# A change to a kernel

A Trainium2 kernel in Tile. Each change is traced through the code before it is run; then its result is given, and at the end why.

## The inputs

From the reference program:

~~~python
D_MODEL = 1024
BATCH = 1
SEQ = 256
DEPTH = 1
MIX_DIM = D_MODEL
HEAD_DIM = 64
ATTN_DIM = MIX_DIM // 2
N_ATTN_HEADS = ATTN_DIM // HEAD_DIM
POOL_DIM = MIX_DIM - ATTN_DIM
POOL_WINDOWS = (2, 4, 8, 16)
N_POOL_GROUPS = len(POOL_WINDOWS)
POOL_GROUP_DIM = POOL_DIM // N_POOL_GROUPS
Q_BLOCK = 128
IN_DIM = POOL_DIM + 3 * ATTN_DIM + N_ATTN_HEADS
N_EXPERT_GROUPS = 4
EXPERTS_PER_GROUP = 8
TOP_K = 2
D_EXPERT = D_MODEL // 2
PLE_DIM = 256
EPS = 1e-6
kernel_name = "hybrid_pool_fox_hmoe_ple"
_drawn_inputs = setup_inputs
def setup_inputs(seed: int = 0) -> dict:
    key = jax.random.key(seed)
    ks = jax.random.split(key, 24)
    L, D, H = DEPTH, D_MODEL, N_ATTN_HEADS
    G, E, F = N_EXPERT_GROUPS, EXPERTS_PER_GROUP, D_EXPERT
    nrm = lambda k, shape, fan_in: jax.random.normal(k, shape, jnp.float32) * (fan_in ** -0.5)
    gain = lambda k, shape: 1.0 + 0.02 * jax.random.normal(k, shape, jnp.float32)
    return {
        "x": jax.random.normal(ks[0], (BATCH, SEQ, D), jnp.float32),
        "p": jax.random.normal(ks[1], (L, BATCH, SEQ, PLE_DIM), jnp.float32),
        "g_mix": gain(ks[2], (L, D)),
        "w_in": nrm(ks[3], (L, D, IN_DIM), D),
        "b_f": jnp.linspace(1.0, 4.0, H, dtype=jnp.float32)[None, :] + 0.1 * jax.random.normal(ks[4], (L, H), jnp.float32),
        "w_pool": nrm(ks[5], (L, N_POOL_GROUPS, POOL_GROUP_DIM, POOL_GROUP_DIM), POOL_GROUP_DIM),
        "s_pool": gain(ks[6], (L, POOL_DIM)),
        "w_out": nrm(ks[7], (L, MIX_DIM, D), MIX_DIM),
        "g_ffn": gain(ks[8], (L, D)),
        "w_grp": nrm(ks[9], (L, D, G), D),
        "b_grp": 0.01 * jax.random.normal(ks[10], (L, G), jnp.float32),
        "w_rt": nrm(ks[11], (L, D, G * E), D),
        "b_rt": 0.01 * jax.random.normal(ks[12], (L, G * E), jnp.float32),
        "w_e_gate": nrm(ks[13], (L, G, E, D, F), D),
        "w_e_up": nrm(ks[14], (L, G, E, D, F), D),
        "w_e_down": nrm(ks[15], (L, G, E, F, D), F),
        "g_ple": gain(ks[16], (L, D)),
        "w_ple_gate": nrm(ks[17], (L, D, D), D),
        "w_ple_proj": nrm(ks[18], (L, PLE_DIM, D), PLE_DIM),
        "g_final": gain(ks[19], (D,)),
    }
def setup_inputs(seed=0):
    import zlib
    import numpy as np
    out = dict(_drawn_inputs(seed))
    spreads = {}
    factors = {'s_pool': 2.706,
     'b_grp': 8.0,
     'b_rt': 17.559,
     'g_ple': 64.0,
     'g_final': 8.009,
     'g_ffn': 3.869}
    for name, (base, spread) in spreads.items():
        noise = np.random.default_rng([zlib.crc32(name.encode()), seed]).standard_normal(out[name].shape)
        drawn = base * np.exp(spread * noise) if base else spread * noise
        out[name] = __import__('jax').numpy.asarray(drawn.astype(out[name].dtype))
    for name, factor in factors.items():
        out[name] = (out[name] * factor).astype(out[name].dtype)
    return out
~~~

## The kernel

This version passes the check below. Parts that the changes do not touch are left out, as marked.

~~~python
from contextlib import ExitStack
import concourse.bass as bass
import concourse.tile as tile
from concourse import mybir
from concourse.masks import make_identity
from concourse._compat import with_exitstack
F32 = mybir.dt.float32
F32R = mybir.dt.float32r
BF = mybir.dt.bfloat16
I32 = mybir.dt.int32
U32 = mybir.dt.uint32
AF = mybir.ActivationFunctionType
ALU = mybir.AluOpType
AX = mybir.AxisListType
# ... lines 15 to 19 left out
def layer_kernel(ctx, tc, x, p, g_mix, w_in, b_f, w_pool, s_pool, w_out, g_ffn, w_grp, b_grp,
# ... lines 21 to 24 left out
    NE, CAP = 32, 32
    const = ctx.enter_context(tc.tile_pool(name="const", bufs=1))
    big = ctx.enter_context(tc.tile_pool(name="big", bufs=1))
    wk = ctx.enter_context(tc.tile_pool(name="wk", bufs=1))
    st = ctx.enter_context(tc.tile_pool(name="st", bufs=1))
    psA = ctx.enter_context(tc.tile_pool(name="psA", bufs=2, space=PSUM))
    psB = ctx.enter_context(tc.tile_pool(name="psB", bufs=4, space=PSUM))
    def acc(name):
        return psA.tile([128, 512], F32, tag="acc", name=name)
    def tb_(name):
        return psA.tile([128, 512], F32, tag="t", name=name)
    def bankB(name):
        return psB.tile([128, 512], F32, tag="b", name=name)
    def region(i, name, dt=F32):
        return big.tile([128, 2048], dt, tag=f"R{i}", name=name)
# ... lines 40 to 43 left out
    def quarter(i, name, dt=F32):
        return big.tile([128, 1024], dt, tag=f"Q{i}", name=name)
# ... lines 46 to 48 left out
    def by_cols(i, name, c0):
        ws = []
        for ch in range(2):
            w = region(i + ch, f"{name}{ch}").rearrange("p (k c) -> p k c", k=8)
            nc.sync.dma_start(w, win_v[:, :, c0 + 256 * ch:c0 + 256 * ch + 256])
            ws.append(w)
        return ws
    w_v = [t for kh in range(2) for t in halves((f"{8 + kh}a", f"{8 + kh}b"), f"w_v{kh}", 4)[0]]
# ... lines 57 to 74 left out
    BD = region(7, "BD")
# ... lines 76 to 90 left out
    for mh in range(4):
        w = region(16 + mh, f"w_o{mh}").rearrange("p (m d) -> p m d", m=2)
        nc.sync.dma_start(w, wo_v[:, 2 * mh:2 * mh + 2, :])
        w_o.append(w)
# ... lines 95 to 98 left out
    def rsqrt_steps(dst, sa, sb, name):
        t = st.tile([128, 3], F32, tag="rs", bufs=3, name=name)
        v, w, z = (t[:, i:i + 1] for i in range(3))
        if sb is None:
            nc.vector.tensor_scalar(v, sa, EPS, None, op0=ALU.add)
        else:
            nc.vector.tensor_scalar(v, sa, EPS, sb, op0=ALU.add, op1=ALU.add)
        yield
        nc.vector.tensor_scalar(z.bitcast(I32), v.bitcast(I32), -0.5, float(0x5F3759DF), op0=ALU.mult, op1=ALU.add)
        yield
        nc.vector.scalar_tensor_tensor(w, z, z, v, op0=ALU.mult, op1=ALU.mult)
        yield
        nc.vector.scalar_tensor_tensor(w, w, -10.0 / 3.0, w, op0=ALU.add, op1=ALU.mult)
        yield
        nc.vector.scalar_tensor_tensor(z, w, 5.0, z, op0=ALU.add, op1=ALU.mult)
        yield
        nc.vector.scalar_tensor_tensor(w, z, z, v, op0=ALU.mult, op1=ALU.mult)
        yield
        nc.vector.scalar_tensor_tensor(z, w, -64.0 / 3.0, z, op0=ALU.add, op1=ALU.mult)
        yield
        nc.vector.tensor_scalar(dst, z, -27.0 / 1024.0, None, op0=ALU.mult)
    def run(*steps):
        steps = list(steps)
        while steps:
            steps = [g for g in steps if next(g, run) is not run]
    def rsqrt(*args):
        run(rsqrt_steps(*args))
    def sumsq(dst, src, name):
        junk = wk.tile([128, src.shape[1]], BF, tag="b", bufs=2, name=name)
        return nc.scalar.activation(junk, src, AF.Square, scale=D ** -0.5, accum_out=dst)
    pin = tc.keep_in_program_order
    def split(dst, src, parts=1, pin=lambda i: i):
        a = src.shape[1] if len(src.shape) == 3 else 1
        hi, lo = (dst[:, z * 1024:(z + 1) * 1024].rearrange("p (a b) -> p a b", a=a) for z in range(2))
        if a == 1:
            hi, lo = hi[:, 0, :], lo[:, 0, :]
        for i in range(parts):
            n = src.shape[1] // parts
            r = slice(i * n, (i + 1) * n)
            pin(nc.scalar.copy(hi[:, r], src[:, r]))
            pin(nc.vector.tensor_tensor(lo[:, r], src[:, r], hi[:, r].bitcast(F32), op=ALU.subtract))
        return hi, lo
    pieces = []
    for k2 in range(4):
        pieces.append((f"v{k2}", w_v[k2]))
    POOL_ORDER = (3, 2, 1, 0)
    for nm, w, order in (("u", w_u, POOL_ORDER), ("q", w_q, range(4)), ("k", w_k, range(4))):
        for m in order:
            pieces.append((f"{nm}{m}", w[m // 2][:, :, (m % 2) * 128:(m % 2) * 128 + 128]))
    for m in range(8):
        pieces.append((f"o{m}", w_o[m // 2][:, m % 2, :]))
    ready = {}
    nsplit = [0]
    def split_upto(n, pin=lambda i: i):
        while nsplit[0] < min(n, len(pieces)):
            i = nsplit[0]
            nm, src = pieces[i]
            ready[nm] = split(region(2 + i % 3, "sp_" + nm, F32R), src, 2 if i == 0 else 1, pin)
# ... lines 157 to 168 left out
    for s in range(4):
        nc.vector.tensor_reduce(rsel[:, s:s + 1], id4[:, :, s, :], axis=AX.XY, op=ALU.add)
# ... lines 171 to 174 left out
    for i in range(2):
        for s in range(4):
            o = 4 * i + 8 * s
            nc.vector.tensor_reduce(hsel[:, i, s:s + 1], ident[:, o:o + 100:33], axis=AX.X, op=ALU.add)
# ... lines 179 to 199 left out
    aTh = region(0, "aTh", F32R).rearrange("p (k t) -> p k t", k=8)
    aTl = region(1, "aTl", F32R).rearrange("p (k t) -> p k t", k=8)
    def x_transposes(tb, kh):
        pt = (tb_ if kh else acc)(f"at{tb}{kh}")
        for k4 in range(4):
            nc.tensor.transpose(pt[:, k4 * 128:(k4 + 1) * 128], X[:, tb, 4 * kh + k4::8], ident)
        return pt.rearrange("p (k t) -> p k t", k=4), wk.tile([128, 4, 128], F32, tag="a", bufs=3, name=f"a32{tb}{kh}")
    def x_gain(ats, tb, kh):
        pt, a32 = ats[tb, kh]
        nc.vector.tensor_tensor(a32, pt, gm[:, 4 * kh:4 * kh + 4, None].to_broadcast([128, 4, 128]), op=ALU.mult)
    def x_split(ats, tb, kh, eng=nc.vector):
        r = (slice(None), slice(4 * kh, 4 * kh + 4), slice(tb * 128, (tb + 1) * 128))
        nc.scalar.copy(aTh[r], ats[tb, kh][1])
        eng.tensor_tensor(aTl[r], ats[tb, kh][1], aTh[r].bitcast(F32), op=ALU.subtract)
# ... lines 214 to 223 left out
    spin = tb_("spin")
    for i in range(8):
        nc.tensor.matmul(spin[:, 0:128], lhsT=ones, rhs=ones, start=True, stop=True)
    ats = {(tb, kh): x_transposes(tb, kh) for kh in range(2) for tb in range(2)}
# ... lines 228 to 243 left out
    ss1 = st.tile([128, 2], F32, name="ss1")
# ... lines 245 to 249 left out
    nc.scalar.copy(wfs[:, :, 0, :], wf)
    nc.vector.tensor_tensor(wfs[:, :, 1, :], wf, wfs[:, :, 0, :].bitcast(F32), op=ALU.subtract)
# ... lines 252 to 258 left out
    U = big.tile([128, 1024], F32, tag="R5b", name="U").rearrange("p (m t) -> p m t", m=4)
    for tb in range(2):
        nc.scalar.activation(V[:, tb, :], ps_v[tb], AF.Copy, scale=r1[:, tb:tb + 1])
    psf = tb_("ps_f")
# ... lines 263 to 266 left out
    psb = tb_("ps_b")
    nc.tensor.matmul(psb[:, :44], lhsT=ones[0:1, :], rhs=rows, start=True, stop=True)
    split_upto(6)
    dg = wk.tile([128, 2, 128], F32, tag="k", bufs=3, name="dg")
    for tb in range(2):
        nc.vector.tensor_scalar(dg[:, tb, :], ident, r1[:, tb:tb + 1], None, op0=ALU.mult)
    fT = wk.tile([16, T], F32, tag="k", bufs=3, name="fT")
# ... lines 274 to 276 left out
    QK = region(6, "QK").rearrange("p (z m t) -> p z m t", z=2, m=4)
    qT, kT = QK[:, 0], QK[:, 1]
    def feature_block(nm, m):
        ps = bankB(f"ps_{nm}{m}")
        wh, wl = ready[f"{nm}{m}"]
        for k in range(8):
            mm3(ps[:, :T], (wh[:, k, :], wl[:, k, :]), (aTh[:, k, :], aTl[:, k, :]), k == 0, k == 7)
        split_upto(nsplit[0] + 1)
        return ps
    def evacuate(ps, dst, m, scl=1.0):
        nc.vector.scalar_tensor_tensor(dst[:, m, :], ps[:, :T], scl, rB, op0=ALU.mult, op1=ALU.mult)
    cTh = [quarter(z, f"cTh{z}", F32R).rearrange("p (m t) -> p m t", m=4) for z in range(2)]
    cTl = [quarter(2, "cTl0", F32R).rearrange("p (m t) -> p m t", m=4)]
    def pool_group(g):
        u, src = U[:, g, :], U[:, g, :]
        for lv in range(g + 1):
            n = 1 << lv
            dst = BD[:, 512 + 256 * (lv % 2):768 + 256 * (lv % 2)]
            nc.gpsimd.tensor_copy(dst[:, 0:n], src[:, 0:n])
            nc.gpsimd.tensor_tensor(dst[:, n:T], src[:, n:T], src[:, 0:T - n], op=ALU.add)
            src = dst
        nc.gpsimd.tensor_tensor(src[:, 0:16], src[:, 0:16], ramp[:, g, :], op=ALU.mult)
        nc.gpsimd.tensor_scalar(src, src, 1.0 / WINDOWS[g], None, op0=ALU.mult)
        nc.gpsimd.tensor_tensor(u, src, u, op=ALU.subtract)
    def pool_map(g):
        ps = bankB(f"ps_y{g}")
        nc.tensor.matmul(ps[:, :T], lhsT=wpl[:, g, :], rhs=U[:, g, :], start=True, stop=True)
        nc.scalar.activation(cTh[0][:, g, :], ps[:, :T], AF.Copy, scale=sp[:, g:g + 1])
        nc.vector.scalar_tensor_tensor(cTl[0][:, g, :], ps[:, :T], sp[:, g:g + 1],
                                       cTh[0][:, g, :].bitcast(F32), op0=ALU.mult, op1=ALU.subtract)
    ps = [feature_block("u", POOL_ORDER[i]) for i in range(2)]
    pss = tb_("ps_s")
    nc.tensor.transpose(pss[:, 0:4], sprow, ident[0:4, 0:4])
    psr = tb_("ps_r")
    for tb in range(2):
        nc.tensor.matmul(psr[:, tb * 128:(tb + 1) * 128], lhsT=ones, rhs=dg[:, tb, :], start=True, stop=True)
    rB = wk.tile([128, T], F32, tag="k", bufs=3, name="rB")
# ... lines 314 to 316 left out
    for i in range(2):
        evacuate(ps[i], U, POOL_ORDER[i])
        pool_group(POOL_ORDER[i])
    LF = wk.tile([128, 2, 4, 32], F32, tag="k", bufs=3, name="LF")
    nc.gpsimd.memset(LF, 0.0)
    warm = st.tile([1, 1], F32, name="warm")
    psz = tb_("ps_z")
    for tb in range(2):
# ... lines 325 to 327 left out
    fz = st.tile([128, 2, 8], F32, name="fz")
    for tb in range(2):
        nc.vector.scalar_tensor_tensor(fz[:, tb, :], psz[:, tb * 8:tb * 8 + 8], r1[:, tb:tb + 1],
                                       bB[:, 0:8], op0=ALU.mult, op1=ALU.add)
    fe = st.tile([128, 2, 8], F32, name="fe")
    nc.vector.scalar_tensor_tensor(fe, fz, -1.0, fz, op0=ALU.mult, op1=ALU.min)
    fm = st.tile([128, 2, 8], F32, name="fm")
    nc.vector.tensor_scalar(fm, fz, 0.0, None, op0=ALU.min)
    nc.scalar.activation(fe, fe, AF.Exp)
    ps = feature_block("u", POOL_ORDER[2])
    evacuate(ps, U, POOL_ORDER[2])
# ... lines 339 to 341 left out
    ps = feature_block("u", POOL_ORDER[3])
    evacuate(ps, U, POOL_ORDER[3])
# ... lines 344 to 349 left out
    ps = feature_block("q", 0)
    evacuate(ps, qT, 0, HD ** -0.5)
    psc = tb_("ps_c")
# ... lines 353 to 356 left out
    chi = wk.tile([128, T], F32R, tag="k", bufs=3, name="chi")
    nc.scalar.copy(chi, psc[:, :T])
    chi = chi.bitcast(F32)
    clo, cpart = BD[:, 1024:1280], BD[:, 1280:1536]
    nc.vector.tensor_tensor(clo, psc[:, :T], chi, op=ALU.subtract)
    def bias_rows(name, tag, hi, lo, one):
        c = wk.tile([128, T], F32R, tag=tag, name=name)
        nc.vector.tensor_scalar(cpart, clo, lo, one, op0=ALU.mult, op1=ALU.add)
        nc.vector.scalar_tensor_tensor(c, chi, hi, cpart, op0=ALU.mult, op1=ALU.add)
# ... lines 366 to 368 left out
    for m in range(1, 4):
        ps = feature_block("q", m)
        evacuate(ps, qT, m, HD ** -0.5)
        if m < 3:
            i = m - 1
            clhs.append(bias_rows(f"clhs{i}", f"c{m}", hsel[:, i, 1:2], hsel[:, i, 3:4], hone[:, i:i + 1]))
    def scores(hp):
        S = [acc(f"S{2 * hp + s}") for s in range(2)]
# ... lines 377 to 390 left out
        for s in range(2):
            nmx = st.tile([128, 2], F32, tag="nmx", bufs=4, name=f"nmx{2 * hp + s}")
            nc.vector.tensor_reduce(nmx[:, 0:1], S[s][:, 0:128], axis=AX.X, op=ALU.max, negate=True)
            nc.vector.tensor_reduce(nmx[:, 1:2], S[s][:, 128:384], axis=AX.X, op=ALU.max, negate=True)
            nmxs.append(nmx)
        for s in range(2):
            Pm = wk.tile([128, 384], F32, tag="a", bufs=3, name=f"P{2 * hp + s}")
            rsum = st.tile([128, 2], F32, tag="rsum", bufs=4, name=f"rsum{2 * hp + s}")
# ... lines 399 to 402 left out
            Ps.append(Pm)
            rsums.append(rsum)
        for s in range(2):
            Pm = Ps[s]
            rinv = st.tile([128, 2], F32, tag="rinv", bufs=4, name=f"rinv{2 * hp + s}")
# ... lines 408 to 411 left out
    def p_transposes(hp, Ps):
        pts = []
        for s in range(2):
            pt = tb_(f"pt{2 * hp + s}")
            for b in range(3):
                nc.tensor.transpose(pt[:, b * 128:(b + 1) * 128], Ps[s][:, b * 128:(b + 1) * 128], ident)
            PT = wk.tile([128, 384], F32, tag="b", bufs=2, name=f"PT{2 * hp + s}")
            nc.scalar.copy(PT, pt[:, :384])
            pts.append(PT)
        return pts
    def values(hp, pts):
        if hp == 0:
            cTl.append(big.tile([128, 1024], F32R, tag="R5b", name="cTl1").rearrange("p (m t) -> p m t", m=4))
        po = tb_(f"pv{hp}")
# ... lines 426 to 432 left out
        nc.scalar.copy(cTh[1][:, hp, :], po[:, :T])
        nc.vector.tensor_tensor(cTl[1][:, hp, :], po[:, :T], cTh[1][:, hp, :].bitcast(F32), op=ALU.subtract)
    po = []
    def out_proj(m, tbs=(0, 1), dhs=(0, 1)):
        if not po:
            po.extend(bankB(f"po{i}") for i in range(4))
        wh, wl = ready[f"o{m}"]
        for tb in tbs:
# ... lines 441 to 448 left out
    for m in range(4):
        ps = feature_block("k", m)
        evacuate(ps, kT, m)
# ... lines 452 to 471 left out
    ss2 = st.tile([128, 2, 2], F32, name="ss2")
    r2 = const.tile([128, 2], F32, name="r2")
    L = st.tile([128, 2, 36], F32, name="L")
    gmx = st.tile([128, 2], F32, name="gmx")
    goh = st.tile([128, 2, 4], F32, name="goh")
    gfi = st.tile([128, 2], F32, name="gfi")
    ML = st.tile([128, 2, 32], F32, name="ML")
    tv = st.tile([128, 2, 8], F32, name="tv")
    ti = st.tile([128, 2, 8], U32, name="ti")
    oh = st.tile([128, 2, 2, 32], BF, name="oh")
    sel = st.tile([128, 2, 32], F32, name="sel")
    pm = ML
    oq0 = wk.tile([128, 2, 128], F32, tag="c0", name="oq0")
    orr0 = wk.tile([128, 2, 128], F32, tag="c1", name="or0")
    selr = st.tile([128, 4], F32, name="selr")
# ... lines 487 to 489 left out
    def add_mixed(tb, dh, eng=nc.vector):
        xs = X[:, tb, dh * 512:(dh + 1) * 512]
        eng.tensor_tensor(xs, xs, po[2 * tb + dh], op=ALU.add)
    def square_half(tb, dh):
        sumsq(ss2[:, tb, dh:dh + 1], X[:, tb, dh * 512:(dh + 1) * 512], f"sq2{tb}{dh}")
    def half_transposes(tb, dh):
        pt = tb_(f"tt{tb}{dh}")
# ... lines 497 to 500 left out
        nc.scalar.copy(tTs[tb][:, dh], pt.rearrange("p (k t) -> p k t", k=4))
    def half_logits(tb, dh):
        if dh == 0:
            psls[tb] = acc(f"ps_l{tb}")
# ... lines 505 to 507 left out
    def norm2(tb):
        return rsqrt_steps(r2[:, tb:tb + 1], ss2[:, tb, 0:1], ss2[:, tb, 1:2], f"r2{tb}")
    def choose_group(tb):
        t1 = slice(tb, tb + 1)
        nc.vector.scalar_tensor_tensor(L[:, tb, :], psls[tb][:, 0:36], r2[:, t1], bB[:, 8:44],
                                       op0=ALU.mult, op1=ALU.add)
        nc.vector.tensor_reduce(gmx[:, t1], L[:, tb, 0:4], axis=AX.X, op=ALU.max)
        nc.vector.scalar_tensor_tensor(goh[:, tb, :], L[:, tb, 0:4], gmx[:, t1], grev,
                                       op0=ALU.is_equal, op1=ALU.mult)
        nc.vector.tensor_reduce(gfi[:, t1], goh[:, tb, :], axis=AX.X, op=ALU.max)
        nc.vector.scalar_tensor_tensor(ML[:, tb, :].rearrange("p (g e) -> p g e", g=4),
                                       goh[:, tb, :, None].to_broadcast([128, 4, 8]), gfi[:, t1],
                                       L[:, tb, 4:36].rearrange("p (g e) -> p g e", g=4),
                                       op0=ALU.subtract, op1=ALU.add)
# ... lines 522 to 530 left out
    def count(tb):
        pcs = pcss[tb] = acc(f"ps_cs{tb}")
# ... lines 533 to 551 left out
    def first_gather(tb, ks):
        for k in ks:
            if k not in g0:
                g0[k] = tb_(f"g0{k}") if k in (4, 5) else bankB(f"g0{k}")
            nc.tensor.matmul(g0[k][:, 0:128], lhsT=X[:, tb, k::8], rhs=orr0[:, tb, :],
                             start=tb == 0, stop=tb == 1)
    def first_gain(ks):
        for k in ks:
            if k % 2:
                nc.scalar.activation(xgs[0][:, k, :], g0[k][:, 0:128], AF.Copy, scale=gf[:, k:k + 1])
# ... lines 562 to 573 left out
    run(norm2(0))
# ... lines 575 to 592 left out
    run(norm2(1), first_slots(0))
# ... lines 594 to 597 left out
    run(first_slots(1))
    first_gather(1, range(4))
    xgs, sws = {}, {}
    xgs[0] = quarter(0, "xg0").rearrange("p (k s) -> p k s", k=8)
    first_gain(range(4))
    for tb in range(2):
        all_slots(tb)
    ngm = st.tile([128, 2], F32, name="ngm")
    nc.gpsimd.tensor_scalar(ngm, gmx, -1.0, None, op0=ALU.mult)
    gex = st.tile([128, 2, 4], F32, name="gex")
    gsum = st.tile([128, 2], F32, name="gsum")
    for tb in range(2):
        nc.scalar.activation(gex[:, tb, :], L[:, tb, 0:4], AF.Exp, bias=ngm[:, tb:tb + 1],
                             accum_out=gsum[:, tb:tb + 1])
    dv = st.tile([128, 2], F32, name="dv")
    nc.gpsimd.tensor_tensor(dv, tv[:, :, 1], tv[:, :, 0], op=ALU.subtract)
    nc.scalar.activation(dv, dv, AF.Exp)
    nc.scalar.activation(warm, dv[0:1, 0:1], AF.Silu)
    comb = st.tile([128, 2, 32], F32, name="comb")
    combf = st.tile([128, 2, 32], F32, name="combf")
    ovi = st.tile([1, 1], I32, name="ovi")
    def combine_weights():
        gw = st.tile([128, 2], F32, name="gw")
        nc.vector.reciprocal(gw, gsum)
        w1 = st.tile([128, 2], F32, name="w1")
        nc.vector.tensor_scalar(w1, dv, 1.0, None, op0=ALU.add)
        nc.vector.reciprocal(w1, w1)
        nc.vector.tensor_mul(w1, w1, gw)
        w2 = st.tile([128, 2], F32, name="w2")
        nc.vector.tensor_mul(w2, w1, dv)
        nc.vector.tensor_tensor(comb, oh[:, :, 0, :], w1[:, :, None].to_broadcast([128, 2, 32]), op=ALU.mult)
        nc.vector.tensor_tensor(combf, oh[:, :, 1, :], w2[:, :, None].to_broadcast([128, 2, 32]), op=ALU.mult)
        nc.vector.tensor_add(comb, comb, combf)
    def check_capacity():
        pct = acc("ps_ct")
        for n in range(4):
            nc.tensor.matmul(pct[:, 0:32], lhsT=ones_bf, rhs=oh[:, n // 2, n % 2, :], start=n == 0, stop=n == 3)
        cmx = st.tile([128, 1], F32, name="cmx")
        nc.vector.tensor_reduce(cmx, pct[:, 0:32], axis=AX.X, op=ALU.max)
        fit = st.tile([128, 1], F32, name="fit")
        nc.vector.tensor_scalar(fit, cmx, float(CAP), None, op0=ALU.is_le)
        nc.vector.tensor_scalar(ovi, cmx[0:1, :], float(CAP), None, op0=ALU.is_gt)
        nc.vector.tensor_scalar(combf, comb, fit, None, op0=ALU.mult)
    wg_v = w_e_gate[0].rearrange("g e (p k) f -> (g e) p k f", k=8)
    wu_v = w_e_up[0].rearrange("g e (p k) f -> (g e) p k f", k=8)
    wd_v = w_e_down[0].rearrange("g e (c p) d -> (g e) p c d", p=128)
    queue = [("8a", "8b"), ("9a", "9b"), 10, 11, 12, 13, 14, 15, 0, 1, 7, 16, 17, 6, 18, 19, 2, 3, 4, ("5a", "5b")]
    def stream(name, src):
        i = queue.pop(0)
        rows = src.shape[1]
        if isinstance(i, tuple):
            ts, row = halves(i, name, rows)
            for z, t in enumerate(ts):
                nc.sync.dma_start(t, src[:, z * rows // 2:(z + 1) * rows // 2, :])
            return i, row
        w = region(i, name).rearrange("p (k c) -> p k c", k=rows)
        nc.sync.dma_start(w, src)
        return i, lambda r: w[:, r, :]
    def whole_region():
        return queue.pop(next(n for n, i in enumerate(queue) if not isinstance(i, tuple)))
    first = [None, None]
    def load_first(z):
        t = quarter(3 - z, f"w_first{z}").rearrange("p (k f) -> p k f", k=2)
# ... lines 661 to 675 stand in the diff
            return load_last()
        es = (2 * pi, 2 * pi + 1)
        gu, dn, used = {}, {}, []
        for kh in range(2):
            for nm, v in (("g", wg_v), ("u", wu_v)):
                for j, e in enumerate(es):
                    if (nm, e, kh) == ("g", 0, 0):
                        load_first(0)
                        gu[nm, j, kh] = lambda r: first[r // 2][:, r % 2, :]
                        continue
                    i, gu[nm, j, kh] = stream(f"w{nm}{e}{kh}", v[e, :, 4 * kh:4 * kh + 4, :])
                    used.append(i)
                    if (nm, e, kh) == ("u", 3, 0):
                        load_first(1)
        for ch in range(2):
            for j, e in enumerate(es):
                i, dn[j, ch] = stream(f"wd{e}{ch}", wd_v[e, :, 2 * ch:2 * ch + 2, :])
                used.append(i)
        if pi == 0:
            used[0:2] = [("8a", "9a"), ("8b", "9b")]
        queue.extend(used)
        return gu, dn
    def one_hots(q):
        oq = wk.tile([128, 2, 128], F32, tag="c0", name=f"oq{q}")
        orr = wk.tile([128, 2, 128], F32, tag="c1", name=f"or{q}")
        for tb in range(2):
            slots(oq[:, tb, :], tb, 4 * q, 4)
            nc.vector.tensor_scalar(orr[:, tb, :], oq[:, tb, :], r2[:, tb:tb + 1], None, op0=ALU.mult)
        return oq, orr
    def gather(q, kh, orr):
        if q not in xgs:
            t = quarter((0, 2)[q % 2], f"xg{q}") if q <= ZQ + 1 else late_rows[:, (q % 2) * 1024:(q % 2 + 1) * 1024]
            xgs[q] = t.rearrange("p (k s) -> p k s", k=8)
        xg = xgs[q]
        pg = tb_(f"pgx{q}{kh}")
        for k4 in range(4):
            for tb in range(2):
                nc.tensor.matmul(pg[:, k4 * 128:(k4 + 1) * 128], lhsT=X[:, tb, 4 * kh + k4::8],
                                 rhs=orr[:, tb, :], start=tb == 0, stop=tb == 1)
        nc.vector.tensor_tensor(xg[:, 4 * kh:4 * kh + 4, :], pg.rearrange("p (k t) -> p k t", k=4),
                                gf[:, 4 * kh:4 * kh + 4, None].to_broadcast([128, 4, 128]), op=ALU.mult)
    def scatter_weights(q, oq):
        oc = wk.tile([128, 2, 128], F32, tag="c2", name=f"oc{q}")
        for tb in range(2):
            nc.vector.tensor_tensor(oc[:, tb, :].rearrange("p (e s) -> p e s", e=4),
                                    oq[:, tb, :].rearrange("p (e s) -> p e s", e=4),
                                    combf[:, tb, 4 * q:4 * q + 4, None].to_broadcast([128, 4, 32]), op=ALU.mult)
        pw = tb_(f"sw{q}p")
        for tb in range(2):
            nc.tensor.transpose(pw[:, tb * 128:(tb + 1) * 128], oc[:, tb, :], ident)
        sw = wk.tile([128, 2, 128], F32, tag="k", bufs=3, name=f"sw{q}")
        nc.scalar.copy(sw, pw[:, :256].rearrange("p (b t) -> p b t", b=2))
        sws[q] = sw
    pair_w = load_pair(0)
    def gate_up(pi, kh, gu, pg):
        xg = xgs[pi // 2]
        for k in range(4 * kh, 4 * kh + 4):
            for c in range(4):
                j = c % 2
                sl = 64 * (pi % 2) + 32 * j
                nc.tensor.matmul(pg[32 * c:32 * c + 32, :], lhsT=xg[:, k, sl:sl + 32],
                                 rhs=gu["gu"[c // 2], j, kh](k % 4), start=k == 0, stop=k == 7,
                                 tile_position=(0, 32 * c))
    def hidden(pi, pg):
        act = wk.tile([128, 512], F32, tag="a", bufs=3, name=f"act{pi}")
# ... lines 741 to 743 left out
    def hidden_transposes(pi, act):
        pa = tb_(f"pa{pi}")
# ... lines 746 to 748 left out
        at = wk.tile([128, 4, 64], F32, tag="b", bufs=2, name=f"at{pi}")
        nc.vector.tensor_copy(at, pa[:, :256].rearrange("p (c s) -> p c s", c=4))
        return at
    def down(pi, act, dn):
        at = hidden_transposes(pi, act)
        pd = acc(f"pd{pi}")
        for c in range(4):
            for gI in range(4):
                j, dh = gI % 2, gI // 2
                nc.tensor.matmul(pd[32 * gI:32 * gI + 32, :], lhsT=at[:, c, 32 * j:32 * j + 32],
                                 rhs=dn[j, c // 2](c % 2)[:, dh * 512:(dh + 1) * 512],
                                 start=c == 0, stop=c == 3, tile_position=(0, 32 * gI))
        return pd
    def stack(pi, pd, ys):
        rs = slice(64 * (pi % 2), 64 * (pi % 2) + 64)
        nc.scalar.copy(ys[rs, 0:512], pd[0:64, :])
        nc.vector.tensor_copy(ys[rs, 512:1024], pd[64:128, :])
    def add_to_x(tb, dh, ps):
        xs = X[:, tb, dh * 512:(dh + 1) * 512]
        nc.vector.tensor_add(xs, xs, ps)
    Y = [bankB(f"Y{i}") for i in range(4)]
    ZQ = 4
    def scatter(q, ys):
        for i in range(4):
            nc.tensor.matmul(Y[i], lhsT=sws[q][:, i // 2, :], rhs=ys[:, (i % 2) * 512:(i % 2 + 1) * 512],
                             start=q == 0, stop=q == ZQ)
    def load_embedding():
        p_in = wk.tile([128, 2, 256], F32, tag="b", bufs=2, name="p_in")
        nc.sync.dma_start(p_in, p[0, 0].rearrange("(b p) e -> p b e", p=128))
        i, wpp = stream("wpp", w_ple_proj[0].rearrange("(k p) c -> p k c", p=128))
        queue.append(i)
        return p_in, wpp
    def embedding(p_in, wpp):
        psp = tb_("ps_p")
# ... lines 783 to 786 left out
        pT = wk.tile([128, 2, T], F32, tag="a", bufs=3, name="pT")
        nc.vector.tensor_copy(pT, psp.rearrange("p (k t) -> p k t", k=2))
        for i in range(4):
            ps = tb_(f"pp{i}")
            for k in range(2):
                nc.tensor.matmul(ps, lhsT=pT[:, k, (i // 2) * 128:(i // 2 + 1) * 128],
                                 rhs=wpp(k)[:, (i % 2) * 512:(i % 2 + 1) * 512], start=k == 0, stop=k == 1)
            nc.scalar.copy(PP[:, i // 2, (i % 2) * 512:(i % 2 + 1) * 512], ps)
    def load_gate():
        v = w_ple_gate[0].rearrange("(q p k) c -> q p k c", q=4, k=2)
        return [stream(f"wpg{i}", v[i])[1] for i in range(4)]
    ys = None
    for pi in range(2 * ZQ + 2):
        q, pr = pi // 2, pi % 2
        gu, dn = pair_w
        if pi == 2:
            PP = region(whole_region(), "PP").rearrange("p (b d) -> p b d", b=2)
            emb = load_embedding()
        if pi == 2 * ZQ + 1:
            wpg = load_gate()
            r_ht = whole_region()
            late_rows = region(whole_region(), "late_rows")
        pair_w = load_pair(pi + 1)
        pg = acc(f"pg{pi}")
        gate_up(pi, 0, gu, pg)
# ... lines 812 to 823 left out
        gate_up(pi, 1, gu, pg)
# ... lines 825 to 833 left out
        pd = down(pi, act, dn)
# ... lines 835 to 844 left out
    for i in range(4):
        add_to_x(i // 2, i % 2, Y[i])
    def dense_path():
        tD = region(r_ht, "tD").rearrange("p (k t) -> p k t", k=8)
        for tb in range(2):
            for kh in range(2):
                pt = tb_(f"td{tb}{kh}")
                for k4 in range(4):
                    nc.tensor.transpose(pt[:, k4 * 128:(k4 + 1) * 128], X[:, tb, 4 * kh + k4::8], ident)
                nc.vector.tensor_copy(tD[:, 4 * kh:4 * kh + 4, tb * 128:(tb + 1) * 128],
                                      pt.rearrange("p (k t) -> p k t", k=4))
        dgd = wk.tile([128, 2, 128], F32, tag="c0", name="dgd")
        prd = tb_("prd")
        for tb in range(2):
            nc.vector.tensor_scalar(dgd[:, tb, :], ident, r2[:, tb:tb + 1], None, op0=ALU.mult)
            nc.tensor.matmul(prd[:, tb * 128:(tb + 1) * 128], lhsT=ones, rhs=dgd[:, tb, :], start=True, stop=True)
        rbd = wk.tile([128, T], F32, tag="c1", name="rbd")
# ... lines 862 to 866 left out
        with tc.For_i(0, NE, 1) as e:
            aD = [wk.tile([128, 2, T], F32, tag="b", bufs=2, name=f"aD{z}") for z in range(2)]
            for c in range(4):
                ph = [acc(f"ph{c}{j}") for j in range(2)]
# ... lines 871 to 880 left out
            cc = st.tile([128, 2], F32, tag="cc", name="cc")
            nc.vector.tensor_copy(cc, comb[:, :, bass.ds(e, 1)].rearrange("p b o -> p (b o)"))
            for dh in range(2):
                pdd = [tb_(f"pdd{dh}{tb}") for tb in range(2)]
                for c in range(4):
                    wdc = wk.tile([128, 512], F32, tag="a", bufs=3, name=f"wdc{dh}{c}")
# ... lines 887 to 891 left out
                for tb in range(2):
                    xs = X[:, tb, dh * 512:(dh + 1) * 512]
                    nc.vector.scalar_tensor_tensor(xs, pdd[tb], cc[:, tb:tb + 1], xs, op0=ALU.mult, op1=ALU.add)
# ... lines 895 to 898 left out
    def chunk2(m):
        q, k = m // 2, m % 2
        return slice(256 * q + k, 256 * (q + 1), 2)
    hT = region(r_ht, "hT").rearrange("p (m t) -> p m t", m=8)
    for tb in range(2):
        for mh in range(2):
            pt = tb_(f"ht{tb}{mh}")
            for m4 in range(4):
                nc.tensor.transpose(pt[:, m4 * 128:(m4 + 1) * 128], X[:, tb, chunk2(4 * mh + m4)], ident)
# ... lines 908 to 911 left out
    NP, NQ = NE // 2, NE // 4
# ... lines 913 to 920 left out
    yTs, zls, ysl, zsl = {}, {}, {}, {}
    def half_of(pi):
        return slice(64 * (pi % 2), 64 * (pi % 2) + 64)
    def gained(pi):
        yTs[pi] = wk.tile([128, 8, 64], F32, tag="a", bufs=3, name=f"yT{pi}")
        pt = tb_(f"yt{pi}")
        rs = half_of(pi)
        for m in range(8):
            nc.tensor.transpose(pt[:, m * 64:(m + 1) * 64], ysl[pi // 2][rs, chunk2(m)], ident[rs, rs])
        nc.vector.tensor_tensor(yTs[pi], pt.rearrange("p (m s) -> p m s", m=8),
                                gpm[:, :, None].to_broadcast([128, 8, 64]), op=ALU.mult)
    def rows_out(pi, pd):
        q = pi // 2
        if pi % 2 == 0:
            ysl[q] = quarter(1, f"ys{q}")
            zsl[q] = quarter(3, f"zs{q}")
        stack(pi, pd, ysl[q])
        gained(pi)
    def z_rows(pi, ms=range(8)):
        if ms[0] == 0:
            zls[pi] = acc(f"zl{pi}")
        for m in ms:
            for dh in range(2):
                nc.tensor.matmul(zls[pi][64 * dh:64 * dh + 64, :], lhsT=yTs[pi][:, m, :],
                                 rhs=wpg[m // 2](m % 2)[:, dh * 512:(dh + 1) * 512],
                                 start=m == 0, stop=m == 7, tile_position=(0, 64 * dh))
        if ms[-1] == 7:
            stack(pi, zls[pi], zsl[pi // 2])
    def y_scatter(q, dh):
        pys = [tb_(f"y{q}{tb}{dh}") for tb in range(2)]
        for tb in range(2):
            nc.tensor.matmul(pys[tb], lhsT=sws[q][:, tb, :], rhs=ysl[q][:, dh * 512:(dh + 1) * 512],
                             start=True, stop=True)
        for tb in range(2):
            add_to_x(tb, dh, pys[tb])
    def z_scatter(q, n=128, gs=range(4)):
        for g in gs:
            for tb in range(2):
                nc.tensor.matmul(logits(g, tb), lhsT=sws[q][0:n, tb, :], rhs=zsl[q][0:n, 256 * g:256 * g + 256],
                                 start=False, stop=False)
    def y_scatters(q):
        for dh in range(2):
            y_scatter(q, dh)
    gfB, last = None, None
    def last_gain():
        nonlocal gfB, last
        gfr = quarter(0, "gfr")
        nc.gpsimd.dma_start(gfr[0:1, :], g_final.rearrange("(o d) -> o d", o=1))
        last = region(r_ht, "last")
        gfB = last[:, 0:D]
        for dh in range(2):
# ... lines 972 to 980 stand in the diff
            nc.vector.tensor_tensor(oq1[:, tb, :].rearrange("p (g s) -> p g s", g=4),
                                    pm[:, tb, NE - 1:NE, None].to_broadcast([128, 4, 32]),
                                    slot1[:, None, :].to_broadcast([128, 4, 32]), op=ALU.is_equal)
            nc.tensor.transpose(ps[:, tb * 128:(tb + 1) * 128], oq1[:, tb, :], ident)
        for tb in range(2):
            nc.tensor.matmul(ps[:, 256:257], lhsT=oq1[:, tb, :], rhs=combf[:, tb, NE - 1:NE],
# ... lines 987 to 994 stand in the diff
        12: ([lambda: z_scatter(5)], [], [lambda: z_rows(12)]),
        13: ([], [last_gain], [lambda: y_scatters(6), lambda: z_rows(13)]),
        14: ([lambda: z_scatter(6)], [last_slots], []),
    }
    def fill(pi, n):
        for f in todo[pi][n]:
            f()
    for pi in range(2 * ZQ + 2, NP - 1):
        gu, dn = pair_w
        pair_w = load_pair(pi + 1)
        pg = acc(f"pg{pi}")
        gate_up(pi, 0, gu, pg)
        fill(pi, 0)
        gate_up(pi, 1, gu, pg)
        act = hidden(pi, pg)
        fill(pi, 1)
        pd = down(pi, act, dn)
        rows_out(pi, pd)
        fill(pi, 2)
    ctx.enter_context(tc.manual_schedule(engines={mybir.EngineType.PE, mybir.EngineType.DVE,
                                                  mybir.EngineType.Activation}))
    pi, Q = NP - 1, NQ - 1
    gu, dn = pair_w
    ss3 = st.tile([128, 2, 2], F32, name="ss3")
# ... lines 1019 to 1025 stand in the diff
        return slice(half_of(pi).start + 32 * j, half_of(pi).start + 32 * j + 32)
    def gate_up1(j, kh):
        if kh == 0:
            pgs[j] = acc(f"pg{pi}{j}")
        for k in range(4 * kh, 4 * kh + 4):
            for c in range(4):
                nc.tensor.matmul(pgs[j][32 * c:32 * c + 32, 0:256], lhsT=xgs[Q][:, k, rows_of(j)],
                                 rhs=gu["gu"[c // 2], j, kh](k % 4)[:, 256 * (c % 2):256 * (c % 2) + 256],
                                 start=k == 0, stop=k == 7, tile_position=(0, 32 * c))
    def hidden1(j):
        a = acts[j] = wk.tile([128, 256], F32, tag="a", bufs=3, name=f"act{pi}{j}")
        nc.scalar.activation(a[64:128, :], pgs[j][0:64, 0:256], AF.Silu)
        nc.vector.tensor_mul(a[64:128, :], a[64:128, :], pgs[j][64:128, 0:256])
    def hidden_transposes1(j):
        pa = tb_(f"pa{pi}{j}")
        for c in range(2):
            nc.tensor.transpose(pa[:, c * 64:(c + 1) * 64], acts[j][64:128, c * 128:(c + 1) * 128],
                                ident[64:128, 64:128])
        ats1[j] = wk.tile([128, 2, 64], F32, tag="b", bufs=2, name=f"at{pi}{j}")
        nc.vector.tensor_copy(ats1[j], pa[:, 0:128].rearrange("p (c s) -> p c s", c=2))
    def down1(j, dh, rhs):
        pd = acc(f"pd{pi}{j}{dh}")
        for c in range(4):
            for g in range(4):
                nc.tensor.matmul(pd[32 * g:32 * g + 32, 0:128],
# ... lines 1051 to 1059 stand in the diff
        pt = tb_(f"yt{pi}{j}{dh}")
        nc.tensor.transpose(pt[:, 0:128], wide[:, j, dh, :], ident)
        nc.vector.tensor_tensor(yTs[pi][:, 4 * dh:4 * dh + 4, 32 * j:32 * j + 32],
                                pt[:, 0:128].rearrange("p (m s) -> p m s", m=4),
                                gpm[:, 4 * dh:4 * dh + 4, None].to_broadcast([128, 4, 32]), op=ALU.mult)
    def z_rows1(j, ms):
        if ms[0] == 0:
            zl1[j] = acc(f"zl{pi}{j}")
        for m in ms:
            for g in range(4):
                nc.tensor.matmul(zl1[j][32 * g:32 * g + 32, 0:256], lhsT=yTs[pi][:, m, 32 * j:32 * j + 32],
                                 rhs=wpg[m // 2](m % 2)[:, 256 * g:256 * g + 256],
                                 start=m == 0, stop=m == 7, tile_position=(0, 32 * g))
    def square3(dh):
        for tb in range(2):
            sumsq(ss3[:, tb, dh:dh + 1], X[:, tb, dh * 512:(dh + 1) * 512], f"sq3{tb}{dh}")
    z_rows(pi - 1, range(2))
    gate_up1(0, 0)
    z_rows(pi - 1, range(2, 6))
    gate_up1(0, 1)
    hidden1(0)
    z_rows(pi - 1, range(6, 8))
    hidden_transposes1(0)
    for dh in range(2):
# ... lines 1084 to 1093 stand in the diff
    gate_up1(1, 1)
    hidden1(1)
    z_scatter(Q, 96, range(2, 4))
    hidden_transposes1(1)
# ... lines 1098 to 1115 stand in the diff
                for g in gs:
# ... lines 1117 to 1123 stand in the diff
    sgs = [wk.tile([128, 512], F32, tag="a", bufs=3, name=f"sg{i}") for i in range(3)] + [last[:, 1024:1536]]
    sl = [(i // 2, slice((i % 2) * 512, (i % 2 + 1) * 512)) for i in range(4)]
    def gate(i):
        tb, ds = sl[i]
        for c in range(2):
            nc.scalar.activation(sgs[i][:, 256 * c:256 * c + 256], logits(2 * (i % 2) + c, tb), AF.Sigmoid,
                                 scale=r3[:, tb:tb + 1])
    def weigh(i):
        tb, ds = sl[i]
        nc.vector.tensor_mul(sgs[i], sgs[i], PP[:, tb, ds])
    def add(i, eng=nc.vector):
        tb, ds = sl[i]
        eng.tensor_tensor(X[:, tb, ds], X[:, tb, ds], sgs[i], op=ALU.add)
    def square(i):
        tb, ds = sl[i]
        sumsq(ss4[:, tb, i % 2:i % 2 + 1], X[:, tb, ds], f"sq4{i}")
    def gain(i, eng=nc.vector):
        tb, ds = sl[i]
        eng.tensor_tensor(sgs[i], X[:, tb, ds], gfB[:, ds], op=ALU.mult)
    def store(i, eng):
        tb, ds = sl[i]
        if eng is nc.vector:
            nc.vector.tensor_scalar(sgs[i], sgs[i], r4[:, tb:tb + 1], None, op0=ALU.mult)
        else:
            nc.scalar.activation(sgs[i], sgs[i], AF.Copy, scale=r4[:, tb:tb + 1])
        (nc.sync if i % 2 else nc.scalar).dma_start(out_v[:, tb, ds], sgs[i])
    def norm4(tb):
        return rsqrt_steps(r4[:, tb:tb + 1], ss4[:, tb, 0:1], ss4[:, tb, 1:2], f"r4{tb}")
    for i in range(4):
        gate(i)
    weigh(0)
    add(0, nc.gpsimd)
    weigh(1)
    add(1)
    weigh(2)
    add(2)
    weigh(3)
    add(3)
    for i in range(4):
        square(i)
    gain(0, nc.gpsimd)
    gain(1, nc.gpsimd)
    gain(2, nc.gpsimd)
    run(norm4(0))
    gain(3)
    store(0, nc.scalar)
    store(1, nc.vector)
    run(norm4(1))
    store(2, nc.scalar)
    store(3, nc.vector)
_INS = ['x', 'p', 'g_mix', 'w_in', 'b_f', 'w_pool', 's_pool', 'w_out', 'g_ffn', 'w_grp', 'b_grp',
        'w_rt', 'b_rt', 'w_e_gate', 'w_e_up', 'w_e_down', 'g_ple', 'w_ple_gate', 'w_ple_proj', 'g_final']
_OUTS = [((1, 256, 1024), 'float32')]
def kernel(**inputs):
# ... lines 1178 to 1184 left out
    for name in _INS:
        a = _np.ascontiguousarray(inputs[name])
        arrays[f"in_{name}_dram"] = a
        args.append(nc.dram_tensor(f"in_{name}_dram", a.shape, _mybir.dt.from_np(a.dtype), kind="ExternalInput").ap())
    for i, (shape, dtype) in enumerate(_OUTS):
        dt = _mybir.dt.from_np(_np.dtype(dtype))
        args.append(nc.dram_tensor(f"out_{i}_dram", shape, dt, kind="ExternalOutput").ap())
# ... lines 1192 to 1195 left out
~~~

## The check

Each version is built for the chip and then run in the instruction-level simulator with its race detector on. The run must end, and the outputs must be finite and agree with the reference within bounds. A version can fail by a data race, a semaphore race, a deadlock, NaN or inf, wrong values, a read of memory that it has not written, or a refusal by the build. The simulator fills memory that was never written with NaN and refuses most reads of bytes that still belong to an earlier tile. Tile gives a tile its slot at its first write; tiles of one tag take their slots in the order in which the code first writes them, while other ready work may be reordered; a deadlock over slots is found when the kernel is built.

## Change 1, to the kernel above

~~~diff
--- before.py
+++ after.py
@@ -661,15 +661,17 @@
         nc.sync.dma_start(t, wg_v[0, :, 2 * z:2 * z + 2, :])
         first[z] = t
     def load_last():
-        gu, dn = {}, {}
+        gu, dn, used = {}, {}, []
         for j in range(2):
             e = NE - 2 + j
             for kh in range(2):
                 for nm, v in (("g", wg_v), ("u", wu_v)):
-                    gu[nm, j, kh] = stream(f"w{nm}{e}{kh}", v[e, :, 4 * kh:4 * kh + 4, :])[1]
+                    i, gu[nm, j, kh] = stream(f"w{nm}{e}{kh}", v[e, :, 4 * kh:4 * kh + 4, :])
+                    used.append(i)
             for h in range(2):
                 part = wd_v[e, :, :, 512 * h:512 * h + 512] if j else wd_v[e, :, 2 * h:2 * h + 2, :]
                 dn[j, h] = stream(f"wd{e}{h}", part)[1]
+        queue.extend(used)
         return gu, dn
     def load_pair(pi):
         if pi == NE // 2 - 1:
@@ -972,9 +974,13 @@
             ps = tb_(f"gfb{dh}")
             nc.tensor.matmul(ps, lhsT=ones[0:1, :], rhs=gfr[0:1, dh * 512:(dh + 1) * 512], start=True, stop=True)
             nc.scalar.copy(gfB[:, dh * 512:(dh + 1) * 512], ps)
-    sw1 = w1 = None
+    swq = sw1 = w = None
     def last_slots():
-        nonlocal sw1, w1
+        nonlocal swq, sw1, w
+        w = st.tile([128, 2], F32, name="w")
+        nc.vector.tensor_reduce(w[:, 0:1], sws[NQ - 1], axis=AX.XY, op=ALU.add)
+        swq = wk.tile([128, 2, 128], F32R, tag="k", bufs=3, name="swq")
+        nc.vector.tensor_scalar(swq, sws[NQ - 1], 0.0, None, op0=ALU.is_gt)
         oq1 = wk.tile([128, 2, 128], F32, tag="c0", name="oq1")
         ps = tb_("sw1p")
         for tb in range(2):
@@ -987,8 +993,7 @@
                              start=tb == 0, stop=tb == 1)
         sw1 = wk.tile([128, 2, 128], F32R, tag="c1", name="sw1")
         nc.scalar.copy(sw1, ps[:, 0:256].rearrange("p (b t) -> p b t", b=2))
-        w1 = st.tile([128, 1], F32, name="w1l")
-        nc.scalar.copy(w1, ps[:, 256:257])
+        nc.scalar.copy(w[:, 1:2], ps[:, 256:257])
     todo = {
         10: ([lambda: z_part(0)], [lambda: z_part(1)], [lambda: z_part(2)]),
         11: ([lambda: z_part(3)], [lambda: z_rows(10)], [lambda: y_scatters(5), lambda: z_rows(11)]),
@@ -1019,7 +1024,8 @@
     r3 = const.tile([128, 2], F32, name="r3")
     pgs, acts, ats1, zl1 = {}, {}, {}, {}
     wide, zhl = (big.tile([128, 512], dt, tag=f"R{i}", name=nm)
-                 for i, dt, nm in zip(queue.pop(), (F32, F32R), ("wide", "zhl")))
+                 for i, dt, nm in zip(queue.pop(0), (F32, F32R), ("wide", "zhl")))
+    yhl = region(whole_region(), "yhl", F32R).rearrange("p (n d) -> p n d", n=2)
     wide = wide.rearrange("p (j d c) -> p j d c", j=2, d=2)
     zh, zlo = zhl[:, 0:256], zhl[:, 256:512]
     def rows_of(j):
@@ -1051,9 +1057,24 @@
                                  lhsT=ats1[j][:, c % 2, 32 * (c // 2):32 * (c // 2) + 32],
                                  rhs=rhs(c)[:, chunk2(g)], start=c == 0, stop=c == 3, tile_position=(0, 32 * g))
         nc.scalar.copy(wide[:, j, dh, :], pd[:, 0:128])
-    def rows1(j, dh, eng):
+    def weighed_pair(d, wt, src):
+        hi, lo = d
+        nc.scalar.activation(hi, src, AF.Copy, scale=wt)
+        nc.vector.scalar_tensor_tensor(lo, src, wt, hi.bitcast(F32), op0=ALU.mult, op1=ALU.subtract)
+    def last_rows(dh):
         for g in range(4):
-            eng.tensor_copy(ysl[Q][rows_of(j), chunk2(4 * dh + g)], wide[32 * g:32 * g + 32, j, dh, :])
+            weighed_pair([yhl[rows_of(1), n, chunk2(4 * dh + g)] for n in range(2)], w[32 * g:32 * g + 32, 1:2],
+                         wide[32 * g:32 * g + 32, 1, dh, :])
+    def y_last(dh):
+        pys = [(acc if tb and dh else tb_)(f"yl{tb}{dh}") for tb in range(2)]
+        for tb in range(2):
+            for n in range(2):
+                nc.tensor.matmul(pys[tb], lhsT=swq[:, tb, :], rhs=yhl[:, n, dh * 512:(dh + 1) * 512],
+                                 start=n == 0, stop=n == 1)
+        return pys
+    def add_last(dh, pys):
+        for tb in range(2):
+            add_to_x(tb, dh, pys[tb])
     def gained1(j, dh):
         if pi not in yTs:
             yTs[pi] = wk.tile([128, 8, 64], F32, tag="a", bufs=3, name=f"yT{pi}")
@@ -1084,10 +1105,12 @@
         down1(0, dh, lambda c: dn[0, c // 2](c % 2)[:, 512 * dh:512 * dh + 512])
     for dh in range(2):
         gained1(0, dh)
-        rows1(0, dh, nc.gpsimd)
+        for g in range(4):
+            nc.gpsimd.tensor_copy(ysl[Q][rows_of(0), chunk2(4 * dh + g)], wide[32 * g:32 * g + 32, 0, dh, :])
     z_rows1(0, range(4))
     gate_up1(1, 0)
     z_rows1(0, range(4, 8))
+    weighed_pair([yhl[0:96, n, :] for n in range(2)], w[0:96, 0:1], ysl[Q][0:96, :])
     for g in range(4):
         nc.scalar.copy(zsl[Q][rows_of(0), 256 * g:256 * g + 256], zl1[0][32 * g:32 * g + 32, 0:256])
     z_scatter(Q, 96, range(2))
@@ -1098,18 +1121,20 @@
     nc.scalar.activation(warm, ones[0:1, 0:1], AF.Sigmoid)
     down1(1, 0, dn[1, 0])
     gained1(1, 0)
-    rows1(1, 0, nc.vector)
+    last_rows(0)
     down1(1, 1, dn[1, 1])
-    y_scatter(Q, 0)
     gained1(1, 1)
-    rows1(1, 1, nc.vector)
+    ys0 = y_last(0)
+    last_rows(1)
+    add_last(0, ys0)
     square3(0)
-    z_rows1(1, range(4))
-    y_scatter(Q, 1)
+    z_rows1(1, range(2))
+    ys1 = y_last(1)
+    z_rows1(1, range(2, 8))
+    add_last(1, ys1)
     square3(1)
-    z_rows1(1, range(4, 8))
-    nc.scalar.activation(zh, zl1[1][:, 0:256], AF.Copy, scale=w1)
-    nc.vector.scalar_tensor_tensor(zlo, zl1[1][:, 0:256], w1, zh.bitcast(F32), op0=ALU.mult, op1=ALU.subtract)
+    run(*(rsqrt_steps(r3[:, tb:tb + 1], ss3[:, tb, 0:1], ss3[:, tb, 1:2], f"r3{tb}") for tb in range(2)))
+    weighed_pair((zh, zlo), w[:, 1:2], zl1[1][:, 0:256])
     for gs in ((0, 1), (2, 3)):
         for tb in range(2):
             for n, part in enumerate((zh, zlo)):
@@ -1117,7 +1142,6 @@
                     rs = slice(32 * g, 32 * g + 32)
                     nc.tensor.matmul(logits(g, tb), lhsT=sw1[rs, tb, :], rhs=part[rs, :], start=False,
                                      stop=tb == 1 and n == 1, tile_position=(32 * g, 0))
-    run(*(rsqrt_steps(r3[:, tb:tb + 1], ss3[:, tb, 0:1], ss3[:, tb, 1:2], f"r3{tb}") for tb in range(2)))
     r4 = const.tile([128, 2], F32, name="r4")
     ss4 = st.tile([128, 2, 2], F32, name="ss4")
     out_v = out[0].rearrange("(b p) d -> p b d", p=128)
~~~

### Trace

1. The hunks in order.
 - `load_last`: collects eight gate and up regions in `used` and appends them to `queue`.
 - `last_slots`: adds `w` [128,2] in `st`, a reduce of `sws[NQ - 1]`, and `swq` (F32R, tag "k"). The old `w1` becomes `w[:, 1:2]`.
 - Tail setup: `queue.pop()` becomes `queue.pop(0)`, and `yhl` takes `whole_region()` as F32R, `n=2, d=1024`.
 - Helpers: `weighed_pair`, `last_rows`, `y_last` and `add_last` replace `rows1`.
 - Tail body, first part: inline GpSimd copies for j=0, then a `weighed_pair` over rows 0:96.
 - Tail body, second part: new order around `y_last`, with PSUM tags "t" and "acc".
 - `r3` steps: moved before the z matmuls.

2. Does `queue.pop(0)` still give a pair of half tags? After `load_pair(0)` the queue has 20 entries, starting 16,17,6. Pair 1 and pair 2 take 12 each, and `PP` then takes 19. The remaining 19-cycle, from 3, is 3,4,T5,T8,T9,10..15,0,1,7,16,17,6,18,2, where T marks a tuple entry. Pairs 3 to 9 advance it by 84, which is 8 modulo 19. `load_gate` therefore takes 13,14,15,0, `r_ht` is 1 and `late_rows` is 7. The 13 left start 16,17,6,18,2,3,4,T5,T8,T9,10,11,12. Pairs 10 to 14 each move the head back by one, to T8,T9,10,11,12,16,17,6,18,2,3,4,T5. `load_last` pops twelve, leaving T5, and `used` = T8,T9,10,11,17,6,18,2 goes behind it. `queue.pop(0)` yields ("5a","5b"), which is what `queue.pop()` gave before. This matches.

3. Which data does `yhl` displace? `whole_region()` skips T8 and T9 and returns 10. Region 10 holds the third stream of `load_last`: e=30, kh=1, "g", read as `gu["g", 0, 1]`. Its only reader is `gate_up1(0, 1)`. The first write to `yhl` is the 0:96 `weighed_pair`, after `z_rows1(0, range(4, 8))` and so later in code. Under Tile that write waits on the slot's release, and no gate matmul waits on `yhl`, so there is no cycle. The size matches the tag at 2048 fp32 elements.

4. Are `w` and `swq` right in value? `sws[7]` is [slot, tb, token], so the XY reduce gives each slot's weight. `is_gt` 0.0 gives the one-hot, and an empty slot has w=0. Hence `swq` times w·y replaces `sws` times y. For expert 31, `w[:, 1:2]` comes from `ps[:, 256:257]` as before, repeated over four 32-row groups by `oq1`. The builder call for `sws[7]` is in left-out lines, but the old `y_scatter(Q, 0)` needed that tile too. Tag "k" has three buffers. `swq` follows the `sws` tiles, and `z_scatter(5)` in entry 12 precedes `last_slots` in entry 14. `y_scatters(5)` is in entry 11, so the slot of `sws[5]` can be free by then. `sws[6]` and `sws[7]` keep theirs.

5. Is all of `yhl` written before `y_last`? `half_of(15)` is 64:128, so `rows_of(0)` is 64:96 and `rows_of(1)` is 96:128. Rows 0:96 come from `ysl[Q][0:96, :]`: 0:64 from `stack` at pi=14, and 64:96 from the eight GpSimd copies (dh 0,1 by g 0..3). Rows 96:128 come from `last_rows`. `chunk2(0)` is 0:256:2, `chunk2(1)` is 1:256:2 and `chunk2(3)` is 257:512:2, so dh=0 fills 0:512, which is exactly what `y_last(0)` reads. The second half is filled before `y_last(1)`. There are no gaps.

6. PSUM slots. Tag "t" runs yt for (1,0), yt for (1,1), yl00, yl10, yl01. yl00 needs the first yt released, whose DVE read precedes it, and yl10 needs the second, read in `gained1(1, 1)`. yl01 needs yl00 released by `add_last(0, ys0)`, issued earlier. Tag "acc" runs pd(1,0), pd(1,1), zl(1), yl11: zl(1) takes the first slot and yl11 the second, freed by the `wide` copy of `down1(1, 1)`. `z_rows1(1, range(2))` leaves zl(1) open, but yl11 is another bank, so its `start` clears nothing of zl(1). The order holds without a cycle.

7. Are the new operands legal? The 0:96 call has `lo` = stt(`ysl[Q][0:96]`, `w[0:96, 0:1]`, `hi`), with all three inputs starting at partition 0. The last call has `src` = `zl1[1]` in PSUM, so `zh` is the only SBUF tensor, and it and `w` start at 0. Both are fine.

8. `last_rows` is different. It calls `weighed_pair([yhl[rows_of(1), n, ...]], w[32 * g:32 * g + 32, 1:2], wide[32 * g:32 * g + 32, 1, dh, :])`. The ACT part has one tensor input and a scale at the same partitions 32g, with output at 96, so it offers no conflict. The DVE part is `nc.vector.scalar_tensor_tensor(lo, src, wt, hi.bitcast(F32), ...)`.
 - g=0: in0 = `wide[0:32]` starts at 0, the scalar `w[0:32]` at 0, in1 = `hi` at 96.
 - g=1: 32, 32, 96.
 - g=2: 64, 64, 96.
 - g=3: 96, 96, 96.
 
 All are SBUF: `wide` is tag R5a, `yhl` is R10, `w` is in `st`. So three of the four trips have two SBUF tensor inputs in different quadrants.

9. Is that only a hang hazard that waits remove? Tile does add waits for later DVE instructions that could hang behind such an instruction, so the hang itself is covered. The vector engine page of the Trainium skill states more: the compiler back end compares the start partitions of the SBUF inputs of `scalar_tensor_tensor`, pointer scalar included, and refuses unequal ones with NCC_IBIR297. Here the starts 0, 0 and 96 are unequal. The removed `rows1` used `tensor_copy` with one input, for which moving partitions is no conflict. Nothing in `weighed_pair` puts `src` in PSUM for this call or stages it at partition 96, so the rule is met at dh=0, g=0.

10. The remaining hunk: `r3` now runs after both `square3` calls, which write all four columns of `ss3`, and before `gate`. The z matmuls do not read it. This is harmless.

11. Weighing: queue, slots, coverage and values hold. The one fault is the stt in `last_rows`, whose SBUF inputs start at partitions 32g and 96. It is certain on every schedule and is met while building, before any run. The doubt left is whether the build applies that start-partition check, since Tile itself tolerates such instructions; without it the version would likely pass. The forecast is a refusal by the build.

Verdict before the run: the build refuses it (chance of passing: 22 in 100).

### Result

The version passed the check.

## Why change 1 passed

A near version deadlocked:

~~~text
DeadlockException: Deadlock detected!
Tile yt1511_3818 (needed by I-3819, InstMatmult from kernel.py::1082) is waiting for a slot of tag 't' of pool 'psA' (bufs=2); all of that tag's slots are held by yl00_3812, yl10_3813.
If the tiles on a line above must be live at the same time, raise bufs= for their tag or give some of them another tag.
  line 1216, in kernel: with _tile.TileContext(nc) as tc:
~~~

From that version to this one:

~~~diff
--- before.py
+++ after.py
@@ -1124,6 +1124,6 @@
     last_rows(0)
     down1(1, 1, dn[1, 1])
+    gained1(1, 1)
     ys0 = y_last(0)
-    gained1(1, 1)
     last_rows(1)
     add_last(0, ys0)
~~~

The place most exposed is PSUM tag "t" of `psA`, `bufs=2`. In the tail its tiles are first written in the order yt(1,0), yt(1,1), yl00, yl10, yl01. The line that keeps it right is `gained1(1, 1)` before `ys0 = y_last(0)`. Each yt tile is read by the multiply inside its own `gained1`, so both slots come free without help from any later line, and yl00 and yl10 take them. yl01 then waits only for yl00, which `add_last(0, ys0)` reads earlier in code. `yl11` goes to tag "acc".

The near version had `ys0 = y_last(0)` first. Its message says yt1511 waits while yl00_3812 and yl10_3813 hold both slots. Those two are released only by `add_last(0, ys0)`, which stands after the multiply of `gained1(1, 1)` and `last_rows(1)`. `tc.manual_schedule` lists PE, DVE and Activation; the DVE adds therefore most likely stay behind a multiply that needs yt1511, which closes the cycle. Swapping the two lines is the whole difference.

The deciding rule, two slots per tag given at first write in code order, comes from the code, the text of the check and the message. The near version produced no program.

The trace in hindsight. Step 9 went wrong, and step 11 rested on it: "Nothing in `weighed_pair` puts `src` in PSUM ... so the rule is met at dh=0, g=0". Step 8's geometry is right: SBUF inputs start at 0, 32 and 64 against `hi` at 96. What was assumed without checking is that this check's build applies the compiler back end's NCC_IBIR297 test. Step 9 itself noted that Tile adds waits for such instructions; that shows that Tile accepts them, not whether the compiler back end does.

The Trainium skill's vector engine page says the compiler back end refuses a `scalar_tensor_tensor` whose SBUF inputs start on different partitions. The build of this check accepted it, so this build did not apply that test to the calls in `last_rows`. The pass does not show that the chip would accept it (not run).

Step 6 visited the real risk and closed it correctly, though without naming the manual schedule. The queue count of step 2 recounts correctly.

To carry over. When a change reorders tiles of a two-slot PSUM tag under a manual schedule, check that each tile's releasing read comes, in code, before the first write that needs its slot. Separately, a back-end rule on VectorE start partitions forecasts a refusal only if the build in question is known to apply it.
